# A change to a kernel

A Trainium2 kernel in raw Bass. Each change is traced through the code before it is run; then its result is given, and at the end why.

## The inputs

From the reference program:

~~~python
D_MODEL = 1024
BATCH = 1
SEQ = 256
DEPTH = 2
CHUNK = 64
HEAD_DIM = 64
ROT_DIM = HEAD_DIM // 4
ROPE_THETA = 500000.0
N_HEADS_A = 6
N_HEADS_B = 5
N_HEADS_C = 5
WIDTH_A = N_HEADS_A * HEAD_DIM
WIDTH_B = N_HEADS_B * HEAD_DIM
WIDTH_C = N_HEADS_C * HEAD_DIM
MIX_WIDTH = WIDTH_A + WIDTH_B + WIDTH_C
IDX_HEADS = 8
IDX_DIM = 64
TOPK_MAX = 256
PREV_CHUNKS = 8
BAND = (PREV_CHUNKS + 1) * CHUNK
REL_CLIP = 128
Q_BLOCK = 128
N_BRANCH = 3
FFN_HIDDEN = -(-8 * D_MODEL // (3 * 256)) * 256
RMS_EPS = 1e-6
FORGET_BIAS_LO = 2.0
FORGET_BIAS_HI = 6.0
SPLIT_SIZES = (WIDTH_A, WIDTH_A, WIDTH_A, IDX_HEADS * IDX_DIM, IDX_DIM, IDX_HEADS,
               3 * WIDTH_B, 3 * WIDTH_C, N_HEADS_C, N_BRANCH * D_MODEL)
IN_WIDTH = sum(SPLIT_SIZES)
N_MIXERS = 2
MOBA_HEADS = 16
MOBA_BLOCK = 256
MOBA_TOPK = 3
MOBA_Q_CHUNK = 32
DIL_GROUPS = ((128, 1), (512, 4), (2048, 16))
DIL_HEADS_PER_GROUP = 4
DIL_HEADS = DIL_HEADS_PER_GROUP * len(DIL_GROUPS)
DIL_BLOCK = 128
def setup_inputs(seed=0):
    out = dict(first_inputs(seed))
    for name, value in second_inputs(seed + 1).items():
        if name != "x":
            out[name + "_2"] = value
    return out
def setup_inputs(seed=0):
    import zlib
    import numpy as np
    out = dict(_drawn_inputs(seed))
    spreads = {}
    factors = {'ada_b': 3.32, 'norm1_g': 3.155}
    for name, (base, spread) in spreads.items():
        noise = np.random.default_rng([zlib.crc32(name.encode()), seed]).standard_normal(out[name].shape)
        drawn = base * np.exp(spread * noise) if base else spread * noise
        out[name] = __import__('jax').numpy.asarray(drawn.astype(out[name].dtype))
    for name, factor in factors.items():
        out[name] = (out[name] * factor).astype(out[name].dtype)
    return out
~~~

## The kernel

This version passes the check below. Parts that the changes do not touch are left out, as marked.

~~~python
from contextlib import ExitStack
import numpy as np
import concourse.bass as bass
from concourse import mybir
F32 = mybir.dt.float32
F32R = mybir.dt.float32r
I32 = mybir.dt.int32
ALU = mybir.AluOpType
ACT = mybir.ActivationFunctionType
AX_X = mybir.AxisListType.X
P = 128
S = 256
NT = S // P
D = 1024
KT = D // P
CW = 512
# ... lines 17 to 27 left out
RMS_EPS, LN_EPS = 1e-6, 1e-5
# ... lines 29 to 42 left out
PROJ_W = GATE + 1
IN_W = GATE + 3 * D
N_PROJ = -(-PROJ_W // CW)
PW = -(-PROJ_W // N_PROJ)
# ... lines 47 to 49 left out
def proj_pieces(j):
    out = []
    for a, b, d in zip(PROJ_SRC, PROJ_SRC[1:], PROJ_DST):
# ... lines 53 to 58 left out
        else:
            out.append([lo - j * PW, d, hi - lo])
    return out
NR = 8
# ... lines 63 to 68 stand in the diff
NV = 5
UNIT_K = 2
SPLIT = 4
DIL_ORDER = (0, 1, 4, 5, 8, 9, 2, 3, 6, 7, 10, 11)
DIL_TILES = ((0, 2, (0, 2)), (1, 3, (4, 1)), (3, 2, (3, 5)))
BRANCHES = ((0, "C"), (1, "C"), (0, "B"), (0, "A"), (1, "B"), (1, "A"))
BRANCH_K = {"A": (0, (0, 1, 2)), "B": (3, (0, 1, 2)), "C": (5, (3, 4, 5))}
def constants():
# ... lines 77 to 79 left out
    parts = [("ident", np.eye(P)), ("eps", np.tile(np.array([[RMS_EPS, LN_EPS]]), (P, 1)))]
    rot = DH // 4
    inv = np.float32(500000.0) ** (-np.arange(0, rot, 2, dtype=np.float32) / np.float32(rot))
    parts.append(("inv", np.tile(inv.astype(np.float32)[None], (P, 1))))
# ... lines 84 to 93 left out
    at, cols = {}, 0
    for name, a in parts:
        at[name] = (cols, cols + a.shape[1])
# ... lines 97 to 100 left out
        self.sem, self.name, self.known, self.new = sem, name, book[0], book[1]
        self.count = 0
    def mark(self, event):
        self.count += 1
        self.new[self.name, event] = self.count
        return 1
    def at(self, event):
        return self.known[self.name, event] if self.known else 1
def plan():
    chunks, stream = [], []
    count = {"w": 0, "ada": 0, "vec": 0}
    pair = [0]
# ... lines 113 to 122 left out
    def chunk(key, src, row0, ktiles, col0, ncols, steps=None):
        c = dict(key=key, kind="gemm", pair=pair[0] % 2, ncols=ncols, units=[])
        pair[0] += 1
        for k0 in range(0, ktiles, UNIT_K):
            n = min(UNIT_K, ktiles - k0)
            u = dict(kind="w", index=count["w"], n=n, ncols=ncols, src=(src, row0 + k0 * P, n, col0, ncols))
            u["tiles"] = [[(k0 + i, i)] for i in range(n)] if steps is None else steps[k0 // UNIT_K]
            count["w"] += 1
            c["units"].append(u)
        chunks.append(c)
        return c
# ... lines 134 to 137 left out
            c["units"].append(dict(kind="w", index=count["w"], n=UNIT_K, ncols=CW, src=("tiles", name, l, n)))
# ... lines 139 to 141 left out
    def vec(name, src, col0, ncols=CW):
        v = dict(kind="vec", index=count["vec"], name=name, src=(src, col0, ncols), ncols=ncols)
        count["vec"] += 1
        return v
    def ada(l, c):
        units = []
# ... lines 148 to 150 left out
        return dict(key=("ada", l, c), kind="ada", units=units, bank=FIRST_BANK.get((l, c), c % 2))
# ... lines 152 to 160 left out
    def put(c, vec_args=None):
# ... lines 162 to 165 left out
    def phase(parts, adas, summed=True, lead=0, tail=0):
        units = [(l, c, n) for l, c in adas for n in range(KT // UNIT_K)]
        made = {}
        total = sum(2 if args[0][0] == "fft" else -(-args[3] // UNIT_K) for _, args in parts) - lead - tail
        seen = sent = 0
        for vec_args, args in parts:
            done = []
            c = tile_chunk(*args) if args[0][0] == "fft" else chunk(*args)
            for n, u in enumerate(c["units"]):
                if vec_args and n == len(c["units"]) - 1:
                    stream.append(vec(*vec_args))
                stream.append(u)
                seen += 1
                while sent * total < (seen - lead) * len(units) and sent < len(units):
                    l, a, i = units[sent]
                    if i == 0:
                        made[l, a] = ada(l, a)
                    last_ = i == KT // UNIT_K - 1
                    if last_ and summed:
                        stream.extend(ada_vecs(l, a))
                    stream.append(made[l, a]["units"][i])
                    if last_:
                        done.append(made[l, a])
                    sent += 1
            if summed:
                chunks.extend(done)
        return list(made.values())
    first = [ada(0, q) for q in range(N_FIRST)]
    chunks.extend(first)
    sums = [u for c in first for u in c["units"]]
    for l in range(DEPTH):
        parts = []
        for j in range(N_PROJ):
# ... lines 199 to 214 stand in the diff
        for j in range(N_GATE):
            parts.append(((("b_gate", l, j), ("b_in", l), GATE + j * CW), (("gate", l, j), ("w_in", l), 0, KT, GATE + j * CW, CW)))
        for cc, b in BRANCHES:
            k0, at = BRANCH_K[b]
            parts.append((None, (("branch", l, cc, b), ("w_branch", l), k0 * P, 3, cc * CW, CW,
                                 [[[(at[0], 0)], [(at[1], 1)]], [[(at[2], 0)]]])))
        late = phase(parts, [(l, 8), (l, 9)] if l == 0 else [], summed=False, tail=4)
# ... lines 222 to 227 left out
        parts = []
# ... lines 229 to 279 left out
def program(nc, ctx, dram, out, cat, book):
    chunks, stream = plan()
    by_key = {c["key"]: c for c in chunks}
# ... lines 283 to 293 left out
    for home, size in (("gates", NG), ("masks", NC), ("mod", 1), ("rows", NPR), ("upper", NU)):
        last_in = {}
        mine = [i for i in ada_ring if home_of(i) == home]
# ... lines 297 to 310 left out
    X, _ = place("x_rows", [P, NT, D])
    O, o_at = place("o_rows", [P, NT, D])
    HT, turned_at = place("turned", [P, KT, 2, S], F32R)
    SUM_LO, _ = place("sum_low", [P, 2, CW], F32R)
    ONES_R, _ = place("ones_rounded", [P, P], F32R)
    ONES = ONES_R[:, :].bitcast(F32)
    RAW, _ = place("raw_units", [P, NR, UNIT_K, CW])
    HI_, _ = place("hi_units", [P, NH, UNIT_K, CW], F32R)
    LO, _ = place("lo_units", [P, NH, UNIT_K, CW], F32R)
    VEC, _ = place("row_vectors", [P, NV, CW])
    PROJ, union = place("proj_rows", [P, NT, PROJ_W])
    GATES, gates_at = place("gate_rows", [P, NT, 3 * D])
    ADA_G, _ = place("ada_units", [P, NG, UNIT_K, CW], at=gates_at)
    ADA_P, _ = place("ada_units_3", [P, NPR, UNIT_K, CW], at=union)
    assert NPR * UNIT_K * CW <= NT * PROJ_W
    AT, _ = place("turned_wide", [P, DFF // P, 2, S], F32R, at=union)
    TG, _ = place("ffn_tanh", [P, 2, NT, CW], at=union + FFN // P * 2 * S * 4)
    RT, _ = place("mlp_relu", [P, 2, NT, CW], at=union + DFF // P * 2 * S * 4)
# ... lines 329 to 331 left out
    MOD, mod_at = place("mod_rows", [P, 6 * D], at=-(-one_end // 64) * 64)
    SUM_HI, _ = place("mod_rounded", [P, 6 * D], F32R, at=mod_at)
    ADA_U, _ = place("ada_units_4", [P, NU, UNIT_K, CW], at=mod_at + 6 * CW * 4)
    free_at = [mod_at]
    def in_mod(name, shape):
        t, at = place(name, shape, at=free_at[0])
# ... lines 338 to 344 left out
    QKV, _ = place("qkv_rows", [P, NT, 3 * D], at=union)
    RTMP, _ = place("rotary_tmp", [P, 2, CW], at=union + DFF // P * 2 * S * 4)
    QKV_END = union + NT * 3 * D * 4
    QKT2, _ = place("qk_turned_2", [P, 3, 2 * S], at=QKV_END)
    PT2, _ = place("probs_turned_2", [P, 6, 3 * P], at=QKV_END + 3 * 2 * S * 4)
# ... lines 350 to 352 left out
    SM, _ = place("scores", [P, 3, 3 * P])
# ... lines 354 to 356 left out
    WHOLE, _ = place("branch_turned", [P, 4, 2, S], F32R, at=o_at)
    MIXED, _ = place("mixed_turned", [P, 2, 2, S], F32R, at=mb_at)
    assert 4 * 2 * S * 4 <= NT * D * 4 and mb_at + 2 * 2 * S * 4 <= cm_at
    BT = [WHOLE[:, 0], WHOLE[:, 1], MIXED[:, 0], MIXED[:, 1], WHOLE[:, 2], WHOLE[:, 3]]
    ADA_M, _ = place("ada_units_2", [P, NC, UNIT_K, CW], at=pt_at)
    assert pt_at + NC * UNIT_K * CW * 4 <= cm_at + HC * 3 * P * 4
    n_early, n_const = cat["inv"][1], cat["dil0"][0]
    CON, _ = place("constants", [P, n_const])
    DILM, _ = place("dilated_masks", [P, 3, S], at=cm_at)
    SMALL, _ = place("small", [P, 420])
    SQ = SM[:, :, :].rearrange("p a b -> p (a b)")[:, 0:NT * CW].rearrange("p (t n) -> p t n", t=NT)
    POS, _ = place("positions_int", [P, NT], I32)
    RB, _ = place("rel_rows", [DEPTH * HB, 2 * REL + 1], at=cm_at)
    RE, _ = place("rel_extended", [DEPTH * HB, 3 * P], at=cm_at + 2048)
    assert max(top) <= nc.sbuf_usable_end, (max(top), nc.sbuf_usable_end)
    scratch = nc.dram_tensor("rel_scratch", [DEPTH * HB, 3 * P], F32)
    def con(name):
        a, b = cat[name]
        return CON[:, a:b]
    used = [0]
    def small(n):
        used[0] += n
# ... lines 379 to 385 stand in the diff
    STAT = small(24)
    FIRST_BIAS, FIRST_GAIN, FIRST_SCALED = NM[:, 0:2 * KT], NM[:, 2 * KT:4 * KT], RS[:, 0:2 * KT]
    MV, RSTD, NMR = small(4), small(2), small(2)
# ... lines 389 to 394 stand in the diff
    def first_values(i):
        return 2 * (MOBA_H, DIL_H)[i] * DH // CW
    def value_unit(i, n):
        return by_key["qkv", i, first_values(i)]["units"][0]["index"] + n
    def value_banks(i, n):
        pair = by_key["qkv", i, first_values(i) + n]["pair"]
        return 2 * pair, 2 * pair + 1
# ... lines 402 to 434 left out
              "rows": [sem(f"ada_in_3_{i}") for i in range(NPR)], "upper": [sem(f"ada_in_4_{i}") for i in range(NU)],
# ... lines 436 to 443 left out
    lo_ready = signal("lo_ready")
# ... lines 445 to 448 left out
    product = signal("product")
    drained = signal("drained")
    turned = signal("turned")
    turned_hi = signal("turned_hi")
    turned_lo = signal("turned_lo")
    rows = signal("rows")
    act_side = signal("act_side")
# ... lines 456 to 469 left out
    chain = signal("chain")
# ... lines 471 to 563 left out
    def _(pool):
        first_gate = by_key["gate", 0, 0]["units"][0]["index"]
        pooled = [i for i in ada_ring if i["home"] == "mod"]
        def modulation_sum(u):
            pool.wait_ge(ada_in["mod"][0], 16 * (u["turn"] + 1))
            total = MOD[:, u["c"] * CW:(u["c"] + 1) * CW]
            for k in range(UNIT_K):
                kt = u["i"] * UNIT_K + k
                part = ada_raw(u)[:, k, :]
                ins = pool.tensor_scalar(part if kt else total, part, COND[:, kt:kt + 1], None, ALU.mult)
                if kt:
                    ins.then_inc(pool_chain.sem, pool_chain.mark(("scaled", u["c"], kt)))
                    pool.wait_ge(pool_chain.sem, pool_chain.at(("scaled", u["c"], kt)))
                    ins = pool.tensor_tensor(total, total, part, ALU.add)
                if k < UNIT_K - 1:
                    ins.then_inc(pool_chain.sem, pool_chain.mark(("added", u["c"], kt)))
                    pool.wait_ge(pool_chain.sem, pool_chain.at(("added", u["c"], kt)))
# ... lines 581 to 588 left out
        for u in (i for i in ring if i["kind"] == "w"):
            s, n, w = u["index"] % NH, u["n"], u["ncols"]
            for p in evened_by_pool(0):
                if u["index"] == value_unit(0, 7 + p):
                    pool.wait_ge(rows.sem, rows.at(("inverse sums", ("two", 0), p)))
# ... lines 594 to 599 left out
            for b in range(n):
                pool.tensor_tensor(LO[:, s, b, 0:w], RAW[:, u["slot"], b, 0:w], HI_[:, s, b, 0:w].bitcast(F32),
                                   ALU.subtract).then_inc(lo_ready.sem, lo_ready.mark((u["index"], b)))
# ... lines 603 to 611 left out
    def _(pe):
        todo = [c for c in chunks]
# ... lines 614 to 618 left out
        def pair_free(c):
# ... lines 620 to 629 left out
            if what == "fft" and i == 0:
                pe.wait_ge(turned_lo.sem, turned_lo.at((("a", 0), "tile", half[0])))
                return
            if c["before"][0] == "mi":
                pe.wait_ge(rows.sem, rows.at(("a2", *c["before"][1:])))
            else:
                pe.wait_ge(drained.sem, drained.at(c["before"]))
        def unit(c, i, A, tiles=range(NT), only=None, amid=None):
            u = c["units"][i]
            if i == 0 and tiles[0] == 0 and not only and c["before"] is not None:
                pair_free(c)
            s, w = u["index"] % NH, u["ncols"]
            nt = [(a, b) for tile in u["tiles"] for a, b in tile]
            pe.wait_ge(hi_ready.sem, hi_ready.at(u["index"]))
            for m, (a, b) in enumerate(nt):
                if only is not None and m != only:
                    continue
                if amid and m == len(nt) - 1:
                    amid()
                for q, (part, W) in enumerate(((0, HI_), (1, HI_), (0, LO))):
# ... lines 650 to 656 stand in the diff
                return
            if tiles[-1] == NT - 1:
                ins.then_inc(unit_used.sem, unit_used.mark(u["index"]))
            elif i == len(c["units"]) - 1:
                ins.then_inc(product.sem, product.mark(("first tile", c["key"])))
        def tile_free(c, i):
            what, l, n = c["before"]
            if what == "mit":
                pe.wait_ge(rows.sem, rows.at(("sum", l, n + i)))
            elif what == "fft" and l == 0:
                if i == 0:
                    pe.wait_ge(rows.sem, rows.at((("a", 0), "hidden", n)))
                else:
                    pe.wait_ge(turned_lo.sem, turned_lo.at((("a", 0), "tile", n)))
            elif what == "fft" and i == 0:
                pe.wait_ge(rows.sem, rows.at(("gate tile", l, n)))
            elif what == "fft":
                pe.wait_ge(drained.sem, drained.at(c["before"]))
            elif i == 0:
                pair_free(c)
        def turned_unit(c, i, A):
            added_up = c["key"][:2] == ("fft", 0)
# ... lines 679 to 685 stand in the diff
                    pe.wait_ge(lo_ready.sem, lo_ready.at((u["index"], b)))
                if added_up:
                    for part in range(2):
                        pe.matmul(bank[:, 0:S], HI_[:, s, b, at:at + P], A[:, kt, part, :], start=kt == 0 and part == 0, stop=False)
                else:
                    pe.matmul(bank[:, :], HI_[:, s, b, at:at + P], A[:, kt, :, :].rearrange("p two s -> p (two s)"), start=kt == 0, stop=False)
                ins = pe.matmul(bank[:, 0:S], LO[:, s, b, at:at + P], A[:, kt, 0, :], start=False, stop=kt == KT - 1)
            ins.then_inc(unit_used.sem, unit_used.mark(u["index"]))
        def turned_product(key, between=None):
# ... lines 695 to 700 left out
        def ending(A, following=None):
# ... lines 702 to 712 left out
        def turn_tile(tag, src, n, ready):
            t, half = n // 2, n % 2
            if n >= 2:
                pe.wait_ge(turned_lo.sem, turned_lo.at((tag, "tile", n - 2)))
# ... lines 717 to 721 left out
            ins.then_inc(turned.sem, turned.mark((tag, "tile", n)))
        def beginning(tag, src, ready, A):
            c = todo.pop(0)
            assert len(c["units"]) == SPLIT
            for i in range(SPLIT):
                pe.wait_ge(turned_lo.sem, turned_lo.at((tag, "tile", i // 2)))
# ... lines 728 to 730 left out
            for i in range(SPLIT):
                pe.wait_ge(turned_lo.sem, turned_lo.at((tag, "tile", 2 + i // 2)))
# ... lines 733 to 738 left out
            pe.wait_ge(by.sem, by.at(c["units"][-1]["index"]))
# ... lines 740 to 742 left out
                    .then_inc(product.sem, product.mark(c["key"]))
                return
            pe.matmul(BANK[SB_[c["bank"]]][:, :], ONES[:, :], MOD[:, n * CW:(n + 1) * CW],
                      start=True, stop=True).then_inc(product.sem, product.mark(c["key"]))
        def gemms(A, n=None, until=None):
# ... lines 748 to 754 left out
        def turn(tag, src, groups, n, ready, ntiles=KT):
            g = groups[n]
            if n >= 2:
                pe.wait_ge(turned_lo.sem, turned_lo.at((tag, groups[n - 2])))
            signal_, event = ready(g)
            pe.wait_ge(signal_.sem, signal_.at(event))
            for t in range(NT):
                for j in range(min(2, ntiles - 2 * g)):
                    ins = pe.transpose(BANK[(TQ, TP)[n % 2]][:, (j * NT + t) * P:(j * NT + t + 1) * P],
                                       src[:, t, (2 * g + j) * P:(2 * g + j + 1) * P], con("ident"))
            ins.then_inc(turned.sem, turned.mark((tag, g)))
        def sums():
            while todo and todo[0]["kind"] == "ada":
                ada_sum(todo.pop(0))
        def turn_and_start(tag, src, ready, A, ntiles=KT, turned_before=0, between=None):
# ... lines 770 to 842 left out
        def last_attention(i):
# ... lines 844 to 901 left out
            def weigh(p):
# ... lines 903 to 907 left out
                elif weighed_before(i, p) is not None:
                    pe.wait_ge(turned_lo.sem, turned_lo.at((out, weighed_before(i, p))))
# ... lines 910 to 917 left out
            def times_out(n, m, p):
                pe.wait_ge(turned_lo.sem, turned_lo.at((out, p)))
# ... lines 920 to 972 left out
        def x_rows(i):
            def ready(t, half):
                if t == 0:
                    return rows, ("h", "final" if i == 0 else ("end2", 0), 0, half)
                return vec_used, ("final_g", half) if i == 0 else ("ln_mlp_b", 0, half)
# ... lines 978 to 994 stand in the diff
        for l in range(DEPTH):
# ... lines 996 to 1016 stand in the diff
            heads = heads_one()
            def weave(k, amid, l=l):
                if 3 <= k < 3 + HC + 1:
                    forget_products(l, k - 3)
                if k < 4 * N_GATE:
                    unit(by_key["gate", l, k // 4], k % 4, HT, amid=amid)
# ... lines 1023 to 1026 left out
            def branch_unit(l, cc, b, u):
                pe.wait_ge(turned_lo.sem, turned_lo.at((("o", l), {"C": (3, 4), "B": (1, 2), "A": (N_PAIRS - 2, N_PAIRS - 1)}[b][u])))
# ... lines 1029 to 1037 left out
                        .then_inc(forget.sem, forget.mark((l, "cols")))
# ... lines 1039 to 1050 left out
            ready = lambda g: (drained, ("branch", l, g // 2, "A"))
# ... lines 1052 to 1065 left out
            first_turn = lambda l=l: turn_ffn(pe, turned, turned_lo, rows, drained, ("a", l), 0, CW // P, BANK, TQ, TP, O, con)
# ... lines 1067 to 1070 left out
        for i in range(2):
# ... lines 1072 to 1076 left out
            first_turn = lambda i=i: turn_ffn(pe, turned, turned_lo, rows, drained, ("a2", i), 0, CW // P, BANK, TQ, TP, O, con)
# ... lines 1078 to 1082 left out
        assert not todo
    def product_ready(e, key):
        c = by_key[key]
        if c["kind"] == "ada":
# ... lines 1087 to 1109 stand in the diff
        done = [0]
        def prep(upto):
            while done[0] < min(upto, len(w_units)):
                u = w_units[done[0]]
                s, n, w = u["index"] % NH, u["n"], u["ncols"]
                raw_ready(act, u)
                if u["index"] >= NH:
                    act.wait_ge(unit_used.sem, unit_used.at(u["index"] - NH))
                act.activation(HI_[:, s, 0:n, 0:w], RAW[:, u["slot"], 0:n, 0:w], ACT.Copy)\
                    .then_inc(hi_ready.sem, hi_ready.mark(u["index"]))
                done[0] += 1
        def bring_exp_table():
            act.activation(NMR[:, 0:1], con("eps")[:, 0:1], ACT.Exp)
        def prep_chunk(key, ahead=NH):
            prep(last_unit[key] + 1 + ahead)
        def turn_hi(tag, A, ntiles=KT, order=None, part=slice(None)):
            for m, g in list(enumerate(order or range(-(-ntiles // 2))))[part]:
                n = min(2, ntiles - 2 * g)
                act.wait_ge(turned.sem, turned.at((tag, g)))
                act.activation(A[:, 2 * g:2 * g + n, 0, :], BANK[(TQ, TP)[m % 2]][:, 0:n * S].rearrange("p (k s) -> p k s", k=n),
                               ACT.Copy).then_inc(turned_hi.sem, turned_hi.mark((tag, g)))
# ... lines 1131 to 1137 stand in the diff
                                     bias=FIRST_SCALED[:, 4 * q + 2 + k:4 * q + 3 + k])
            ins.then_inc(act_side.sem, act_side.mark(("whole", q)))
            act.wait_ge(act_side.sem, act_side.at(("whole", q)))
            act.activation(HT[:, 2 * q:2 * q + 2, 0, :], bank[:, :].rearrange("p (k s) -> p k s", k=2), ACT.Copy)\
                .then_inc(turned_hi.sem, turned_hi.mark((("n1", 0), q)))
        def unit_rows(half):
# ... lines 1144 to 1147 left out
            ins.then_inc(act_side.sem, act_side.mark(("unit rows", half)))
        def turn_hi_ffn(tag, j, n):
            for t in range(NT):
                act.wait_ge(turned.sem, turned.at((tag, j, t)))
                act.activation(AT[:, 4 * j:4 * j + n, 0, t * P:(t + 1) * P], BANK[(TQ, TP)[t]][:, 0:n * P].rearrange("p (k s) -> p k s", k=n),
                               ACT.Copy).then_inc(turned_hi.sem, turned_hi.mark((tag, j, t)))
        def hidden_hi(tag, n, h):
            act.wait_ge(rows.sem, rows.at((tag, "hidden", n)))
            act.activation(AT[:, n, 0, :], h, ACT.Copy).then_inc(turned_hi.sem, turned_hi.mark((tag, "hidden", n)))
        def turn_hi_tile(tag, A, n):
            t, half = n // 2, n % 2
            act.wait_ge(turned.sem, turned.at((tag, "tile", n)))
            act.activation(A[:, 4 * half:4 * half + 4, 0, t * P:(t + 1) * P],
                           BANK[(TQ, TP)[n % 2]][:, :].rearrange("p (k s) -> p k s", k=4), ACT.Copy)\
                .then_inc(turned_hi.sem, turned_hi.mark((tag, "tile", n)))
# ... lines 1163 to 1175 left out
        def bring_root_table(tag):
            act.activation(NMR[:, 0:1], con("eps")[:, 0:1], ACT.Sqrt).then_inc(act_chain.sem, act_chain.mark(("table", tag)))
# ... lines 1178 to 1204 left out
        def pair_hi(l, h):
# ... lines 1206 to 1209 left out
            ins.then_inc(turned_hi.sem, turned_hi.mark((("o", l), p)))
        def even_probs(tag, h):
            act.wait_ge(rows.sem, rows.at(("inverse sums", tag, h)))
# ... lines 1213 to 1251 left out
        def last_attention(i):
# ... lines 1253 to 1265 left out
            def group_exp(s):
                act.wait_ge(rows.sem, rows.at(("group_max", s)))
                part = group_bank(s)[:, 0:HALF * NT]
# ... lines 1269 to 1361 left out
        act.activation(CT, COND, ACT.Tanh, scale=0.5).then_inc(act_side.sem, act_side.mark("cond"))
        act.dma_start(NM[:, 0:4 * KT], dram["first_columns"]).then_inc(first_in, 16)
# ... lines 1364 to 1368 left out
        for t in range(NT):
            act.wait_ge(x_in[t], 16)
            ins = act.activation(O[:, t, :], X[:, t, :], ACT.Square, accum_out=STAT[:, t:t + 1])
        ins.then_inc(act_side.sem, act_side.mark(("squares", ("n1", 0))))
        act.wait_ge(act_side.sem, act_side.at(("squares", ("n1", 0))))
        act.activation(RSTD, STAT[:, 0:NT], ACT.Sqrt, scale=1.0 / D, bias=con("eps")[:, 0:1])\
            .then_inc(act_side.sem, act_side.mark(("root", ("n1", 0))))
        unit_rows(0)
# ... lines 1377 to 1388 stand in the diff
                act.wait_ge(rows.sem, rows.at("rel"))
                act.dma_start(scratch[:, :], RE[:, :]).then_inc(scratch_in, 16)
            for j in range(N_PROJ):
                prep_chunk(("proj", l, j))
# ... lines 1393 to 1403 left out
                if (l, j) == (1, 0):
                    act.wait_ge(ada_used.sem, ada_used.at(by_key["ada", 1, 5]["units"][-1]["index"]))
# ... lines 1406 to 1487 left out
    def _(dve):
        v = nc.vector
        step = [0]
        def link(ins):
            step[0] += 1
            ins.then_inc(chain.sem, chain.mark(step[0]))
            dve.wait_ge(chain.sem, step[0])
        def tell(ins, signal_, event):
            ins.then_inc(signal_.sem, signal_.mark(event))
            dve.wait_ge(signal_.sem, signal_.at(event))
# ... lines 1498 to 1513 left out
        def ada_upto(n):
            while ada_done[0] < len(ada_units) and ada_units[ada_done[0]][0] < n:
# ... lines 1516 to 1521 left out
                dve.wait_ge(ada_in[u["home"]][u["slot"]], 16 * (u["turn"] + 1))
                raw = ada_raw(u)
                partial = BANK[SB_[by_key["ada", u["l"], u["c"]]["bank"]]][:, :]
                for k in range(UNIT_K):
                    kt = u["i"] * UNIT_K + k
# ... lines 1527 to 1529 left out
                    total = MOD[:, cols] if kt == KT - 1 and not in_two(u["l"], u["c"]) else partial
# ... lines 1531 to 1541 left out
        def ada_drain(key):
# ... lines 1543 to 1546 left out
            ada_drained.append(key)
            name = {2: "norm1_g", 3: "norm1_g", 8: "norm2_g", 9: "norm2_g"}.get(c)
            if name is None:
                tell(v.tensor_tensor(MOD[:, cols], bank[:, :], b, ALU.add), drained, key)
# ... lines 1551 to 1553 left out
            tell(v.scalar_tensor_tensor(MOD[:, cols], bank[:, :], 1.0, g, ALU.add, ALU.mult), drained, key)
        order = [c["key"] for c in chunks]
        def before(key):
            i = order.index(key)
            nxt = next((c for c in chunks[i + 1:] if c["kind"] == "gemm"), None)
            if nxt is not None:
                ada_upto(pos_in_stream[min(nxt["units"][-1]["index"] + 1, len(pos_in_stream) - 1)])
# ... lines 1561 to 1566 left out
        def turn_lo(tag, A, ntiles=KT, order=None, part=slice(None)):
            for m, g in list(enumerate(order or range(-(-ntiles // 2))))[part]:
                n = min(2, ntiles - 2 * g)
                dve.wait_ge(turned_hi.sem, turned_hi.at((tag, g)))
                tell(v.tensor_tensor(A[:, 2 * g:2 * g + n, 1, :], BANK[(TQ, TP)[m % 2]][:, 0:n * S].rearrange("p (k s) -> p k s", k=n),
                                A[:, 2 * g:2 * g + n, 0, :].bitcast(F32), ALU.subtract),
                    turned_lo, (tag, g))
        def turn_lo_ffn(tag, j, n):
            for t in range(NT):
                dve.wait_ge(turned_hi.sem, turned_hi.at((tag, j, t)))
# ... lines 1577 to 1579 left out
        def hidden_lo(tag, n, h):
            dve.wait_ge(turned_hi.sem, turned_hi.at((tag, "hidden", n)))
# ... lines 1582 to 1584 left out
        def turn_lo_tile(tag, A, n):
            t, half = n // 2, n % 2
            dve.wait_ge(turned_hi.sem, turned_hi.at((tag, "tile", n)))
            part = A[:, 4 * half:4 * half + 4, :, t * P:(t + 1) * P]
            tell(v.tensor_tensor(part[:, :, 1, :], BANK[(TQ, TP)[n % 2]][:, :].rearrange("p (k s) -> p k s", k=4),
                                 part[:, :, 0, :].bitcast(F32), ALU.subtract), turned_lo, (tag, "tile", n))
        def first_sum(q, kt):
            u = by_key["ada", 0, q]["units"][kt // UNIT_K]
            part, partial = ada_raw(u)[:, kt % UNIT_K, :], BANK[SB_[0]][:, :]
# ... lines 1594 to 1604 stand in the diff
                link(ins)
# ... lines 1606 to 1614 stand in the diff
            link(v.scalar_tensor_tensor(scales(FIRST_BIAS), scales(FIRST_BIAS), 1.0, scales(FIRST_GAIN), ALU.add, ALU.mult))
        def across_norm(take, norm, next_tag):
            take(0, 0)
            take(0, 1)
            norm(0)
            if next_tag is not None:
# ... lines 1621 to 1632 left out
        def across_rms(key, gain, factor, tag, coef, shift, next_tag):
# ... lines 1634 to 1640 left out
            def norm(t):
                first, second = pair_banks((*key[:2], 0))[t], pair_banks(key)[t]
                if coef is not None:
                    ins = v.tensor_tensor(second[:, :], X[:, t, CW:2 * CW], MOD[:, coef + CW:coef + 2 * CW], ALU.mult)
                    if t:
                        tell(ins, drained, key)
# ... lines 1647 to 1709 left out
        def tables():
            dve.wait_ge(rel_in, 16)
            link(v.tensor_scalar(RE[:, 0:S], RB[:, 1:S + 1], 1 / SCALE, None, ALU.mult))
            say(v.tensor_scalar(RE[:, S:3 * P], RB[:, 2 * REL:2 * REL + 1].to_broadcast([DEPTH * HB, P]), 1 / SCALE, None, ALU.mult), "rel")
        def angles():
            dve.wait_ge(pos_in, 16)
            dve.wait_ge(const_in, 16)
            link(v.tensor_copy(POSF, POS[:, :]))
            for t in range(NT):
                link(v.tensor_scalar(ANG[:, 8 * t:8 * t + 8], con("inv"), POSF[:, t:t + 1], None, ALU.mult))
            magic = float(1.5 * 2 ** 23)
            two_pi = 2 * np.pi
# ... lines 1722 to 1729 stand in the diff
            pi_in = float(np.nextafter(np.float32(np.pi), np.float32(0)))
            say(v.tensor_scalar(SIN, RED, pi_in, -pi_in, ALU.min, ALU.max), "sin")
            link(v.tensor_scalar(KR, RED, float(np.pi / 2), -float(two_pi), ALU.is_gt, ALU.mult))
            link(v.scalar_tensor_tensor(RED, RED, float(np.pi / 2), KR, ALU.add, ALU.add))
            say(v.tensor_scalar(COS, RED, pi_in, -pi_in, ALU.min, ALU.max), "cos")
        for kt in range(2):
# ... lines 1736 to 1747 stand in the diff
                for q in range(N_FIRST):
                    more = q + 1 < N_FIRST
                    if more:
                        first_sum(q + 1, 0)
                    first_columns(q)
# ... lines 1753 to 1763 stand in the diff
            def tables_to_psum():
                v.tensor_copy(BANK[TP][:, 0:NT * 8], COS)
                link(v.tensor_copy(BANK[TP][:, NT * 8:2 * NT * 8], SIN))
            def rope(col, n, l, event=None):
                for t in range(NT):
# ... lines 1769 to 1776 left out
                    link(v.tensor_tensor(d, x1, sn, ALU.mult))
                    v.tensor_tensor(x1, a, b, ALU.subtract)
                    ins = v.tensor_tensor(x2, c, d, ALU.add)
                    if t == NT - 1 and event:
# ... lines 1781 to 1789 stand in the diff
                for t in range(NT):
# ... lines 1791 to 1802 stand in the diff
            dve.wait_ge(late_const_in, 16)
            z = PROJ[:, :, FC:FC + HC]
            as2 = lambda a: a.rearrange("p (t h) -> p t h", t=NT)
            link(v.tensor_scalar(as2(ZN), z, -1.0, None, ALU.mult))
# ... lines 1807 to 1825 left out
            def pair_lo(h, l=l):
                p = (h - HI) // 2
                dve.wait_ge(turned_hi.sem, turned_hi.at((("o", l), p)))
# ... lines 1829 to 1837 left out
                    dve.wait_ge(forget.sem, forget.at((l, "cols")))
# ... lines 1839 to 1847 left out
            def late(k, pair_out, l=l):
# ... lines 1849 to 1852 left out
                if u > 0 and u % 4 == 0:
# ... lines 1854 to 1858 left out
                    tell(v.tensor_tensor(GATES[:, 1, j * CW:(j + 1) * CW], banks[1][:, :], b, ALU.add), drained, key)
# ... lines 1860 to 1871 left out
            def branch_out(cc, b, l=l):
# ... lines 1873 to 1881 left out
                if b == "C":
                    tell(ins, drained, key)
# ... lines 1884 to 1997 left out
        def last_attention(i):
# ... lines 1999 to 2040 left out
            def out_lo(p):
                kt = out_tile(heads[2 * p])
# ... lines 2043 to 2054 left out
            def group_weights(s):
# ... lines 2056 to 2058 left out
                total = RR[:, s * 2 * NT:(s + 1) * 2 * NT]
# ... lines 2060 to 2152 left out
    chunks, _ = plan()
# ... lines 2154 to 2173 left out
def in_quarters(inputs):
    w, b, g = (np.asarray(inputs[name])[0] for name in ("ada_w", "ada_b", "norm1_g"))
    half = CW // 2
    cols = [np.concatenate([np.arange(D + q * half, D + (q + 1) * half), np.arange(q * half, (q + 1) * half)]) for q in range(N_FIRST)]
# ... lines 2178 to 2180 left out
    columns = np.concatenate([b[c].reshape(4, P) for c in cols] + gains).T
# ... lines 2182 to 2194 left out
~~~

## The check

Each version is built for the chip and then run in the instruction-level simulator with its race detector on. The run must end, and the outputs must be finite and agree with the reference within bounds. A version can fail by a data race, a semaphore race, a deadlock, NaN or inf, wrong values, a read of memory that it has not written, or a refusal by the build. The simulator fills memory that was never written with NaN and refuses most reads of bytes that still belong to an earlier tile. The race detector takes semaphore waits and drains, with what follows from them, as order. Queue order serves between TensorE's matmuls and transposes, except in the row-tile case below; on another engine it does not order a compute instruction's write after an earlier compute instruction's read, whatever the distance. It also counts as data races, when nothing orders them, two engines on one PSUM bank and 32-partition quadrant, reads included; two matmuls from different row tiles of one tiling mode into one bank and quadrant; and two Pool instructions in which different Q7 cores both read or both write the same 16 partitions, the cores being counted from each operand's start partition. A wait on an engine's compute instruction covers its earlier compute instructions. Most reads of SBUF or PSUM bytes last written under another tensor's name are refused, padding included.

## Change 1, to the kernel above

~~~diff
--- before.py
+++ after.py
@@ -63,6 +63,8 @@
 NG, NC = 6, 3
 NPR, NU = 7, 3
 N_FIRST = 4
+N_OPEN = 3
+PAIRS = ((0, 1), (2, 3), (5, 7))
 FIRST_BANK = {(0, q): 0 for q in range(N_FIRST)}
 ADA_HOME = (("gates",) * 8 + ("mod",) * 2 + ("masks",) * 2, ("masks",) * 6 + ("gates",) * 4 + ("masks",) * 2)
 NH = 5
@@ -199,16 +201,17 @@
             n = min(PW, PROJ_W - j * PW)
             parts.append(((("b_in", l, j), ("b_in", l), j * PW, n), (("proj", l, j), ("w_in", l), 0, KT, j * PW, n)))
         if l == 0:
-            (vec0, args0), (vec1, args1) = parts[:2]
-            c0, c1 = chunk(*args0), chunk(*args1)
-            behind = {4: (c0, 0), 5: (c1, 0), 8: (c0, 1), 9: (c1, 1), 12: (c0, 2), 13: (c1, 2)}
+            opening = [chunk(*args) for _, args in parts[:N_OPEN]]
+            opening[2]["pair"] = 2
+            per = KT // UNIT_K
             for n, u in enumerate(sums):
                 stream.append(u)
-                if n in behind:
-                    c, i = behind[n]
-                    stream.append(c["units"][i])
-            stream.extend((c0["units"][3], c1["units"][3], vec(*vec0), vec(*vec1)))
-            phase(parts[2:], [(l, c) for c in (4, 5, 6, 7)])
+                q, i = divmod(n, per)
+                if q and i in (0, 1, 3):
+                    stream.append(opening[min(i, 2)]["units"][q - 1])
+            stream.extend(c["units"][N_FIRST - 1] for c in opening)
+            stream.extend(vec(*vec_args) for vec_args, _ in parts[:N_OPEN])
+            phase(parts[N_OPEN:], [(l, c) for c in (4, 5, 6, 7)])
         else:
             phase(parts, [(l, c) for c in (6, 7, 8, 9)], lead=6)
         parts = []
@@ -379,7 +382,7 @@
         assert used[0] <= 420
         return SMALL[:, used[0] - n:used[0]]
     COND, CT = small(KT), small(KT)
-    POSF, ANG, KR, RED, COS, SIN = (small(NT), *(small(NT * 8) for _ in range(5)))
+    POSF, COS, SIN, KR = small(NT), *(small(NT * 8) for _ in range(3))
     MAX8 = small(16)
     ZA, ZU, ZL, LF, F8 = (small(NT * HC) for _ in range(5))
     MX, NM, RS, RR = (small(48) for _ in range(4))
@@ -389,6 +392,9 @@
     BANK = [ctx.enter_context(nc.psum_tensor(f"bank{i}", [P, CW], F32)) for i in range(8)]
     SB_ = (4, 5)
     TQ, TP = 6, 7
+    COLUMNS = BANK[SB_[0]][:, CW - 4 * N_FIRST:CW]
+    ANG, TURNS, RED = (BANK[SB_[0]][:, n * NT * 8:(n + 1) * NT * 8] for n in range(3))
+    assert PW <= 464
     ZN, ZE, ZD = (BANK[TP][:, 3 * P + n * NT * HC:3 * P + (n + 1) * NT * HC] for n in range(3))
     ONE = dict(score=1, turn=3, weigh=3, qk=QKT, pt=PT, n_pt=2, n_qk=2, tp=(TP,) * (HI + HB + HC + HA - 2) + SB_)
     HALF = DIL_H // 2
@@ -650,7 +656,7 @@
                     if q == 2:
                         pe.wait_ge(lo_ready.sem, lo_ready.at((u["index"], b)))
                     for t in tiles:
-                        ins = pe.matmul(BANK[2 * c["pair"] + t][:, 0:w], (A[a] if A is BT else A[:, a])[:, part, t * P:(t + 1) * P], W[:, s, b, 0:w],
+                        ins = pe.matmul(BANK[PAIRS[c["pair"]][t]][:, 0:w], (A[a] if A is BT else A[:, a])[:, part, t * P:(t + 1) * P], W[:, s, b, 0:w],
                                         start=(i == 0 and m == 0 and q == 0),
                                         stop=(i == len(c["units"]) - 1 and m == len(nt) - 1 and q == 2))
             if only is not None and only < len(nt) - 1:
@@ -679,7 +685,7 @@
             u = c["units"][i]
             tile_free(c, i)
             s = u["index"] % NH
-            bank = BANK[2 * c["pair"] + i]
+            bank = BANK[PAIRS[c["pair"]][i]]
             for kt in range(KT):
                 b, at = divmod(kt * P, CW)
                 if at == 0:
@@ -978,17 +984,24 @@
             return ready
         pe.wait_ge(const_in, 16)
         pe.wait_ge(rows.sem, rows.at("ones"))
-        columns = BANK[SB_[1]]
         quarters = [todo.pop(0) for _ in range(N_FIRST)]
         def column_sums(q):
             pe.wait_ge(ada_used.sem, ada_used.at(quarters[q]["units"][-1]["index"]))
             for j in range(4):
-                ins = pe.matmul(columns[:, 4 * q + j:4 * q + j + 1], MOD[:, q * CW + j * P:q * CW + (j + 1) * P], ONES[:, 0:1],
+                ins = pe.matmul(COLUMNS[:, 4 * q + j:4 * q + j + 1], MOD[:, q * CW + j * P:q * CW + (j + 1) * P], ONES[:, 0:1],
                                 start=j == 0, stop=j == 3)
             ins.then_inc(product.sem, product.mark(("columns", q)))
         def keep_running(n, bank):
             for _ in range(n):
                 pe.matmul(bank[:, :], con("ident"), ada_raw(quarters[0]["units"][0])[:, 0, :], start=True, stop=True)
+        def turn_quarter(q):
+            if q:
+                pe.wait_ge(turned_lo.sem, turned_lo.at((("n1", 0), q - 1)))
+            pe.wait_ge(act_side.sem, act_side.at(("unit rows", q // 2)))
+            for t in range(NT):
+                for j in range(2):
+                    ins = pe.transpose(BANK[TQ][:, (j * NT + t) * P:(j * NT + t + 1) * P], O[:, t, (2 * q + j) * P:(2 * q + j + 1) * P], con("ident"))
+            ins.then_inc(turned.sem, turned.mark((("n1", 0), q)))
         first_unit = quarters[0]["units"][0]
         pe.wait_ge(ada_in[first_unit["home"]][first_unit["slot"]], 16)
         keep_running(4, BANK[3])
@@ -996,21 +1009,19 @@
             n1_rows = lambda t, half: (rows, ("h", ("n1", 1), t, half))
             n2_rows = lambda t, half, l=l: (rows, ("h", ("n2", l), t, half))
             if l == 0:
-                tag = ("n1", l)
-                c0, c1 = todo.pop(0), todo.pop(0)
-                ready = lambda g: (act_side, ("unit rows", g // 2))
-                turn(tag, O, range(4), 0, ready)
-                turn(tag, O, range(4), 1, ready)
+                c0, c1, c2 = (todo.pop(0) for _ in range(N_OPEN))
+                turn_quarter(0)
                 column_sums(0)
                 keep_running(2, BANK[3])
                 for q in range(N_FIRST):
-                    pe.wait_ge(turned_lo.sem, turned_lo.at((tag, q)))
+                    pe.wait_ge(turned_lo.sem, turned_lo.at((("n1", 0), q)))
                     unit(c0, q, HT)
-                    if q + 2 < N_FIRST:
-                        turn(tag, O, range(4), q + 2, ready)
                     if q + 1 < N_FIRST:
-                        column_sums(q + 1)
-                    unit(c1, q, HT)
+                        turn_quarter(q + 1)
+                        unit(c1, q, HT, amid=lambda: column_sums(q + 1))
+                    else:
+                        unit(c1, q, HT)
+                    unit(c2, q, HT)
             else:
                 beginning(("n1", l), O, n1_rows, HT)
             gemms(HT, until=("proj",))
@@ -1087,23 +1098,23 @@
             e.wait_ge(product.sem, product.at(key))
             return [BANK[SB_[c["bank"]]]]
         e.wait_ge(unit_used.sem, unit_used.at(last_unit[key]))
-        return [BANK[2 * c["pair"] + t] for t in range(NT)]
+        return [BANK[PAIRS[c["pair"]][t]] for t in range(NT)]
     def tile_product(e, key, i):
         c = by_key[key]
         e.wait_ge(unit_used.sem, unit_used.at(c["units"][i]["index"]))
-        return BANK[2 * c["pair"] + i]
+        return BANK[PAIRS[c["pair"]][i]]
     def pair_parts(p):
         if p == 2:
             return (BT[2], 0, DH), (BT[3], DH, P)
         return (((BT[0], BT[1], None, BT[4], BT[5], HT[:, 0], HT[:, 1], HT[:, 2])[p], 0, P),)
     def pair_banks(key):
-        return [BANK[2 * by_key[key]["pair"] + t] for t in range(NT)]
+        return [BANK[PAIRS[by_key[key]["pair"]][t]] for t in range(NT)]
     def tile_ready(e, key, t):
         if t == 0:
             e.wait_ge(product.sem, product.at(("first tile", key)))
         else:
             e.wait_ge(unit_used.sem, unit_used.at(last_unit[key]))
-        return BANK[2 * by_key[key]["pair"] + t]
+        return BANK[PAIRS[by_key[key]["pair"]][t]]
     @block.scalar
     def _(act):
         w_units = [i for i in ring if i["kind"] == "w"]
@@ -1131,7 +1142,7 @@
         def first_hi(q):
             act.wait_ge(rows.sem, rows.at(("columns", q)))
             act.wait_ge(turned.sem, turned.at((("n1", 0), q)))
-            bank = BANK[(TQ, TP)[q % 2]]
+            bank = BANK[TQ]
             for k in (0, 1):
                 part = bank[:, k * S:(k + 1) * S]
                 ins = act.activation(part, part, ACT.Identity, scale=FIRST_SCALED[:, 4 * q + k:4 * q + k + 1],
@@ -1377,12 +1388,12 @@
         for l in range(DEPTH):
             if l == 0:
                 for q in range(N_FIRST):
-                    prep(2 * q + 1)
+                    prep(N_OPEN * q + 1)
                     first_hi(q)
                     if q == 0:
                         unit_rows(1)
-                    prep(2 * q + 2)
-                prep(2 * N_FIRST + 3)
+                    prep(N_OPEN * (q + 1))
+                prep(N_OPEN * N_FIRST + 2)
                 for what, dst in (("sin", SIN), ("cos", COS)):
                     act.wait_ge(rows.sem, rows.at(what))
                     act.activation(dst, dst, ACT.Sin).then_inc(act_side.sem, act_side.mark(what))
@@ -1594,11 +1605,11 @@
             if kt % UNIT_K == 0:
                 dve.wait_ge(ada_in[u["home"]][u["slot"]], 16)
                 ada_done[0] += 1
+            mine = MOD[:, q * CW:(q + 1) * CW]
             if kt == 0:
-                ins = v.tensor_scalar(partial, part, COND[:, kt:kt + 1], None, ALU.mult)
+                ins = v.tensor_scalar(mine, part, COND[:, kt:kt + 1], None, ALU.mult)
             else:
-                total = MOD[:, q * CW:(q + 1) * CW] if kt == KT - 1 else partial
-                ins = v.scalar_tensor_tensor(total, part, COND[:, kt:kt + 1], partial, ALU.mult, ALU.add)
+                ins = v.scalar_tensor_tensor(mine if kt == KT - 1 else partial, part, COND[:, kt:kt + 1], mine if kt == 1 else partial, ALU.mult, ALU.add)
             if kt % UNIT_K:
                 tell(ins, ada_used, u["index"])
             else:
@@ -1606,9 +1617,13 @@
         def first_columns(q):
             dve.wait_ge(product.sem, product.at(("columns", q)))
             cols = slice(4 * q, 4 * q + 4)
-            sums = BANK[SB_[1]][:, cols]
+            sums = COLUMNS[:, cols]
             link(v.tensor_tensor(sums, sums, FIRST_GAIN[:, cols], ALU.mult))
             say(v.tensor_tensor(FIRST_SCALED[:, cols], sums, FIRST_BIAS[:, cols], ALU.add), ("columns", q))
+        def first_lo(q):
+            dve.wait_ge(turned_hi.sem, turned_hi.at((("n1", 0), q)))
+            tell(v.tensor_tensor(HT[:, 2 * q:2 * q + 2, 1, :], BANK[TQ][:, :].rearrange("p (k s) -> p k s", k=2),
+                                 HT[:, 2 * q:2 * q + 2, 0, :].bitcast(F32), ALU.subtract), turned_lo, (("n1", 0), q))
         def first_constants():
             dve.wait_ge(first_in, 16)
             scales = lambda a: a.rearrange("p (q four) -> p q four", q=N_FIRST)[:, :, 0:2]
@@ -1722,8 +1737,8 @@
             c1 = float(np.float32(6.28125))
             c2 = float(np.float32(round((two_pi - c1) * 2 ** 21) / 2 ** 21))
             c3 = float(np.float32(two_pi - c1 - c2))
-            link(v.tensor_scalar(KR, ANG, float(1 / two_pi), magic, ALU.mult, ALU.add))
-            link(v.tensor_scalar(KR, KR, -magic, None, ALU.add))
+            link(v.tensor_scalar(TURNS, ANG, float(1 / two_pi), magic, ALU.mult, ALU.add))
+            link(v.tensor_scalar(KR, TURNS, -magic, None, ALU.add))
             link(v.scalar_tensor_tensor(RED, KR, -c1, ANG, ALU.mult, ALU.add))
             link(v.scalar_tensor_tensor(RED, KR, -c2, RED, ALU.mult, ALU.add))
             link(v.scalar_tensor_tensor(RED, KR, -c3, RED, ALU.mult, ALU.add))
@@ -1736,12 +1751,13 @@
             first_sum(0, kt)
         dve.wait_ge(const_in, 16)
         say(v.tensor_scalar(ONES_R[:, :], con("ident"), 0.0, 1.0, ALU.mult, ALU.add), "ones")
-        for kt in range(2, 6):
+        for kt in range(2, 4):
             first_sum(0, kt)
+        first_constants()
+        tables()
         dve.wait_ge(act_side.sem, act_side.at(("root", ("n1", 0))))
         say(v.reciprocal(RR[:, 0:NT], RSTD), "inverse root")
-        first_constants()
-        for kt in range(6, KT):
+        for kt in range(4, KT):
             first_sum(0, kt)
         for l in range(DEPTH):
             if l == 0:
@@ -1753,11 +1769,10 @@
                     if more:
                         first_sum(q + 1, 1)
                         first_sum(q + 1, 2)
-                    turn_lo(("n1", 0), HT, part=slice(q, q + 1))
+                    first_lo(q)
                     if more:
                         for kt in range(3, KT):
                             first_sum(q + 1, kt)
-                tables()
                 angles()
                 ada_drained.extend(("ada", 0, q) for q in range(N_FIRST))
             tmp = SM[:, :, :].rearrange("p a b -> p (a b)")
@@ -1781,9 +1796,10 @@
                         say(ins, event)
                     else:
                         link(ins)
+            opened = N_OPEN if l == 0 else 1
             for j in range(N_PROJ):
                 key = ("proj", l, j)
-                if j < N_PROJ - 1:
+                if (l or j >= opened) and j < N_PROJ - 1:
                     before(key)
                 b = vec_ready(dve, ("b_in", l, j))
                 banks = product_ready(dve, key)
@@ -1791,12 +1807,14 @@
                     for at, to, m in proj_pieces(j):
                         ins = v.tensor_tensor(PROJ[:, t, to:to + m], banks[t][:, at:at + m], b[:, at:at + m], ALU.add)
                 tell(ins, drained, key)
-                if j == 0:
+                if j == opened - 1:
                     if l == 0:
                         dve.wait_ge(act_side.sem, act_side.at("cos"))
                     tables_to_psum()
-                if j == 1:
+                if j == max(1, opened - 1):
                     rope(QA, 2 * HA, l)
+                if l == 0 and j == opened - 1:
+                    before(key)
                 if j == 3:
                     rope(QI, HI + 1, l, ("keys", l))
                 after(key)
~~~

### Trace

1. The hunks, in order.
- Constants: `N_OPEN = 3`, `PAIRS = ((0, 1), (2, 3), (5, 7))`.
- `plan`: three opening chunks; the third gets pair 2; the stream is rewoven.
- Small buffers: ANG, TURNS and RED move to bank 4, columns 0 to 47; COLUMNS is bank 4, columns 496 to 511.
- PE: bank lookup goes through PAIRS; `turn_quarter` uses only bank 6; c0, c1, c2 are interleaved.
- Bank helpers: PAIRS again.
- ACT: `first_hi` uses bank 6; the prep counts become 3q+1, 3(q+1) and 14.
- DVE: `first_sum` starts in MOD; `first_columns` reads COLUMNS; new `first_lo`; TURNS in the angles; `tables` and `first_constants` move earlier; `before`, `tables_to_psum` and `rope` shift in layer 0.

2. Stream by hand. KT = 8 and UNIT_K = 2 give `per = 4`, so there are 16 sums. At n=4 (q=1, i=0) c0[0] enters, at n=5 c1[0], at n=7 c2[0]. At n=8, 9, 11 come the second units and at 12, 13, 15 the third. Then c0[3], c1[3], c2[3] and three vectors follow. That is 12 weight units in the order c0, c1, c2, which is also PE's order.

3. Do the HI slots cycle? `prep` goes by stream position, while `index` comes from `count["w"]`. As created, c2[0] has index 8 and would wait for unit 3, which PE uses later. The earlier interleaving of two chunks also had indices differing from positions, and `pos_in_stream[... index + 1]` and `prep(last_unit[key] + 1 + ahead)` treat the index as a stream position. That agrees only if the end of `plan`, left out, numbers by stream. The deciding lines are not shown; what is printed leans towards stream numbering.

4. With stream numbering, ACT runs thus. q=0: position 0, `first_hi(0)`, `unit_rows(1)`, positions 1 and 2. q=1: position 3, `first_hi(1)`, position 4, and position 5 waits for use of 0. q=2: 6 waits for 1, then `first_hi(2)`, 7 waits for 2, 8 waits for 3. q=3: 9 waits for 4; after `first_hi(3)`, 10 waits for 5 and 11 for 6. `prep(14)`: 12 waits for 7, 13 for 8. PE uses each awaited unit before it needs the new one. No cycle forms.

5. RAW has eight slots. Position 8 is the first to reuse one, that of c0[0], which needs only Pool's `lo_ready` for that unit. Position 11 reuses that of position 3. These proceed without later loads.

6. PE against DVE on `column_sums`. PE waits for `ada_used` of the quarter's last unit; DVE has then finished kt=7, its last access to bank 4 in that quarter's `first_sum`. DVE next runs `first_sum(q + 1, 0)`, which writes only `mine` in MOD, so PE's writes to bank 4 meet no DVE access. `first_columns(q)` waits for the product signal before it reads. The `amid` call waits for quarter q+1, whose DVE work depends on `first_lo(q)`, hence on `turned_hi(q)`, already passed by PE. It closes at first, middle and last q.

7. After `first_columns`, `first_sum(q + 1, 1)` overwrites all 512 columns of bank 4, COLUMNS included. Is that write ordered after the final read of `sums`? The read ends in `say(..., ("columns", q))`, and the body of `say` is left out. `rope` chooses `say(ins, event)` or `link(ins)` as alternatives; `link` waits, and `tell` waits too. This points to a `say` that waits for its own increment. The suspicion stays small but not fully closed.

8. Matmul bits in bank 4: `start=j == 0` clears the bank's bits without changing data, as the Trainium skill's PSUM page states. Columns j=1 to 3 then overwrite. No other group is open there, since c2 is in bank 5.

9. Operands. `first_sum` kt=1 reads `part` and `mine` from SBUF and writes PSUM; kt=2 to 6 have one PSUM input; kt=7 returns to MOD. In the angles, `KR` is SBUF beside `ANG` or `RED`, so one tensor input is PSUM, within the limit of one on the PSUM page. TURNS feeds KR alone. All are fp32. RED's last read, for COS, is covered by the later `tell` on `drained` before any ada partial writes bank 4.

10. Bank 6: `turn_quarter(q)` waits for `turned_lo(q - 1)`, DVE's last read. ACT waits for `turned`, DVE for `turned_hi`. Bank 6 therefore has one engine at a time.

11. Banks 5 and 7 for c2. Ada chunk (0, 5) sums in bank 5, but DVE's `before` is skipped for j=0, 1, 2 and called only after j=2 is drained. `tables_to_psum` writes bank 7 after that same drain. `tell` waits on the drain. PE's ada sums need DVE's partial first. Closed. For layer 1 `opened` is 1, restoring tables at 0 and rope at 1.

12. Chunk reuse: the counter gives c3 pair 1 and c4 pair 0, so c3 follows c1 by pair and c4 follows c0. The assignment of `c["before"]` is left out; taken by pair, c2 has none and does not wait.

13. Does holding back `before` starve anything? Drains of proj 0 to 2 need positions up to 11 and three vectors, all streamed ahead of the phase. NV = 5 holds the three. Of the phase's ada units, position 12 lies behind none and position 13 behind only one, whose slot is free after the sums.

14. `tables` now runs after kt=3. It waits for `rel_in` and writes RE at `cm_at + 2048`. Could an early ada unit lie there? `first_sum` waits for a plain 16, so its 16 units are in first turns, some perhaps in ADA_M. ADA_M is 3 × 4096 = 12288 bytes from `pt_at`; the distance to `cm_at` and the issue of the RB load are left out. Nothing printed shows an overlap or a load that waits for later sums. `first_constants` waits for `first_in`, issued by ACT ahead of the squares.

15. COS and SIN are ready before ACT's `Sin`, and DVE waits for "cos" at j=2, while ACT reaches it after position 13, which needs use of c2[2] only. Rope at j=2 has both chunks of QA drained.

16. Weighing: no certain fault appears in the printed lines. The riskiest new access is the overwrite of COLUMNS by `first_sum(q + 1, 1)`, closed by `say` if it waits as `link` does. Unit numbering and the placement of RB are the other residual risks. The forecast is a pass.

Verdict before the run: it passes the check (chance of passing: 72 in 100).

### Result

The version passed the check. It also gave the right result on a Trainium2 chip.

## Why change 1 passed

A near version failed with a data race:

~~~text
PsumBankConflict: PSUM bank conflict (core 0): DVE READ(bank5) and the earlier PE WRITE(bank5) both use PSUM bank 5, partitions 0-31, and nothing orders them: the earlier instruction is PE instruction #57 and engine DVE is only synchronized with PE instructions through #40.
Prior Instruction I-2927 :  PE Matmult wait:S[lo_ready]>=6 out=[dt.float32@bank5_set:[[512, 128], [1, 458]]] in=[dt.float32r@lo_units_56_set+2560:[[5120, 128], [1, 458]], dt.float32r@turned_51_set+512:[[4096, 128], [1, 128]]] start_tensor_calc=False stop_tensor_calc=False tile_size=(128, 128) tile_position=(0, 0) 
[cut]
~~~

From that version to this one:

~~~diff
--- before.py
+++ after.py
@@ -393,6 +393,6 @@
     SB_ = (4, 5)
     TQ, TP = 6, 7
-    COLUMNS = BANK[SB_[1]][:, 464:464 + 4 * N_FIRST]
-    ANG, TURNS, RED = (BANK[TP][:, 464 + n * NT * 8:464 + (n + 1) * NT * 8] for n in range(3))
+    COLUMNS = BANK[SB_[0]][:, CW - 4 * N_FIRST:CW]
+    ANG, TURNS, RED = (BANK[SB_[0]][:, n * NT * 8:(n + 1) * NT * 8] for n in range(3))
     assert PW <= 464
     ZN, ZE, ZD = (BANK[TP][:, 3 * P + n * NT * HC:3 * P + (n + 1) * NT * HC] for n in range(3))
@@ -1606,9 +1606,9 @@
                 dve.wait_ge(ada_in[u["home"]][u["slot"]], 16)
                 ada_done[0] += 1
+            mine = MOD[:, q * CW:(q + 1) * CW]
             if kt == 0:
-                ins = v.tensor_scalar(partial, part, COND[:, kt:kt + 1], None, ALU.mult)
+                ins = v.tensor_scalar(mine, part, COND[:, kt:kt + 1], None, ALU.mult)
             else:
-                total = MOD[:, q * CW:(q + 1) * CW] if kt == KT - 1 else partial
-                ins = v.scalar_tensor_tensor(total, part, COND[:, kt:kt + 1], partial, ALU.mult, ALU.add)
+                ins = v.scalar_tensor_tensor(mine if kt == KT - 1 else partial, part, COND[:, kt:kt + 1], mine if kt == 1 else partial, ALU.mult, ALU.add)
             if kt % UNIT_K:
                 tell(ins, ada_used, u["index"])
~~~

The easiest place to break is the third opening chunk. `opening[2]["pair"] = 2` with `(5, 7)` in `PAIRS` gives `unit(c2, q, HT)` bank 5, while DVE still reads the column sums. The near version kept those in `BANK[SB_[1]]`, which is bank 5. Its message decodes to c2's first unit: `lo_units` offset 2560 is slot 2, b = 1, and `turned` offset 512 is a = 1, part 0, written to bank 5. PE issues `column_sums(1)` amid c1 and then c2's first unit, with no wait for DVE's read. The reader is likely `first_columns(1)`; the message does not name its line. The columns 464 and up were disjoint from c2's 458, which does not help: by the message and the PSUM page, the rule is per bank and 32-partition quadrant.

This version puts COLUMNS in `BANK[SB_[0]]`, bank 4, where no opening chunk writes. That needs the second hunk. `first_sum(q + 1, 0)` runs before `first_columns(q)`, so in bank 4 it would meet PE's sums and overwrite them; it now writes `mine` in MOD. DVE returns to bank 4 at kt = 1, after `first_columns(q)` has waited for `product`. PE waits for `ada_used` of the quarter's last unit before it writes there. A column sum in bank 5 with `start=j == 0` would also clear c2's written bits (not run).

The trace in hindsight. The forecast was right. Step 6 decided it, with step 8's remark that c2 is in bank 5: bank 4's accesses alternate through `ada_used` and `product`, and `first_sum(q + 1, 0)` stays in MOD. Steps 3, 5, 7, 12, 13 and 14 rested on left-out lines or a guess: unit numbering, RAW slots, the body of `say`, `before`, ada slots and the placement of RB. The pass settles these for the check. The near message also supports stream numbering, since c2's first unit sits in slot 2 with `lo_ready` at 6, two marks for each of three units.

To carry over. When a new accumulation is given a PSUM bank, list every small scratch region in that bank and find the wait between each other engine's access and the matmuls; disjoint columns do not separate them. When scratch moves to another bank, also recheck the writes issued before its last reader.
